# A change to a kernel

A Trainium2 kernel in Tile for eight cores. Each change is traced through the code before it is run; then its result is given, and at the end why.

## The inputs

From the reference program:

~~~python
D_MODEL = 1024
BATCH = 1
SEQ = 1024
DEPTH = 1
D_MIX = D_MODEL
SB_HEADS = 8
HEAD_DIM = 64
SB_WIDTH = SB_HEADS * HEAD_DIM
CONV_GROUPS = 8
CONV_WIDTH = D_MIX - SB_WIDTH
CONV_K = 3
SB_BLOCK = 128
N_KEYS = 128
N_EXPERTS = N_KEYS * N_KEYS
PEER_HEADS = 8
PEER_DK = 256
D_HALF = PEER_DK // 2
PEER_TOPK = 16
PEER_CHUNK = 128
EPS = 1e-6
kernel_name = "hymba_sb_conv_peer_block"
_drawn_inputs = setup_float32
def setup_float32(seed: int = 0) -> dict:
    key = jax.random.key(0)
    ks = jax.random.split(key, 14)
    f32 = jnp.float32
    nrm = lambda k, shape, s: jax.random.normal(k, shape, f32) * s
    gain = lambda k, shape: 1.0 + 0.02 * jax.random.normal(k, shape, f32)
    return {
        "x": jax.random.normal(ks[0], (BATCH, SEQ, D_MODEL), f32),
        "mix_norm_g": gain(ks[1], (DEPTH, D_MODEL)),
        "w_in": nrm(ks[2], (DEPTH, D_MODEL, 3 * SB_WIDTH + 3 * CONV_WIDTH), D_MODEL ** -0.5),
        "conv_w": nrm(ks[3], (DEPTH, CONV_K, CONV_WIDTH), 0.5),
        "conv_b": nrm(ks[4], (DEPTH, CONV_WIDTH), 0.02),
        "attn_out_g": gain(ks[5], (DEPTH, SB_WIDTH)),
        "conv_out_g": gain(ks[6], (DEPTH, CONV_WIDTH)),
        "w_out": nrm(ks[7], (DEPTH, D_MIX, D_MODEL), D_MIX ** -0.5),
        "ffn_norm_g": gain(ks[8], (DEPTH, D_MODEL)),
        "peer_wq": nrm(ks[9], (DEPTH, D_MODEL, PEER_HEADS * PEER_DK), D_MODEL ** -0.5),
        "peer_keys": nrm(ks[10], (DEPTH, 2, PEER_HEADS, N_KEYS, D_HALF), D_HALF ** -0.5),
        "peer_u": nrm(ks[11], (DEPTH, N_EXPERTS, D_MODEL), D_MODEL ** -0.5),
        "peer_v": nrm(ks[12], (DEPTH, N_EXPERTS, D_MODEL), 0.5),
        "final_norm_g": gain(ks[13], (D_MODEL,)),
    }
def setup_float32(seed=0):
    import zlib
    import numpy as np
    out = dict(_drawn_inputs(seed))
    spreads = {}
    factors = {}
    for name, (base, spread) in spreads.items():
        noise = np.random.default_rng([zlib.crc32(name.encode()), seed]).standard_normal(out[name].shape)
        drawn = base * np.exp(spread * noise) if base else spread * noise
        out[name] = __import__('jax').numpy.asarray(drawn.astype(out[name].dtype))
    for name, factor in factors.items():
        out[name] = (out[name] * factor).astype(out[name].dtype)
    return out
def setup_inputs():
    return {k: jnp.asarray(v).astype(jnp.bfloat16) for k, v in setup_float32(0).items()}
~~~

## The kernel

This version passes the check below. Lines that stand in the diff are not repeated here, as marked.

~~~python
import concourse.bass as bass
from concourse import mybir
ACT = mybir.ActivationFunctionType
OP = mybir.AluOpType
BF = mybir.dt.bfloat16
F32 = mybir.dt.float32
I32 = mybir.dt.int32
AX = mybir.AxisListType
GROUPS = [list(range(8))]
def input_shard_spec():
    return {
        "peer_u": (None, ("core_a", "core_b", "hbm"), None),
        "peer_v": (None, ("core_a", "core_b", "hbm"), None),
    }
def kernel(tc, ins, outs):
    nc = tc.nc
    x_d = ins["x"][0]
    w_in_d = ins["w_in"][0]
    w_out_d = ins["w_out"][0]
    wq_d = ins["peer_wq"][0]
    keys_d = ins["peer_keys"][0]
    u_d = ins["peer_u"][0]
    v_d = ins["peer_v"][0]
    out_d = outs[0][0]
    pid = nc.sync.partition_id()
    def exchange(out_ap, in_ap, **pat):
        with tc.collective(replica_groups=GROUPS, shared_outs=[out_ap], sems=1) as cc:
            (recv,) = cc.sems
            inc = cc.remote_dma_broadcast_einops(out_ap, in_ap, remote_sem=recv, **pat)
            cc.wait_inc(recv, inc, acquire=[out_ap])
    pers_cm = tc.sbuf_pool(name="pers", bufs=1)
    pers = pers_cm.__enter__()
    ps_cm = tc.psum_pool(name="psum", bufs=1)
# ... lines 34 to 45 stand in the diff
    nc.gpsimd.iota(di[:], [[1, 128]], base=0, channel_multiplier=-1)
    df = tmp.tile([128, 128], F32, name="df")
    nc.vector.tensor_copy(df[:], di[:])
    ident = pers.tile([128, 128], BF, name="ident")
    nc.vector.tensor_single_scalar(ident[:], df[:], 0.0, op=OP.is_equal)
    cmask = pers.tile([128, 128], BF, name="cmask")
    nc.vector.tensor_single_scalar(cmask[:], df[:], 0.0, op=OP.is_gt)
    negL = pers.tile([128, 128], BF, name="negL")
    nc.vector.tensor_scalar(negL[:], df[:], 0.0, -1.0, op0=OP.is_le, op1=OP.mult)
    bad = pers.tile([128, 128], BF, name="bad")
    nc.vector.tensor_scalar(bad[:], df[:], 0.0, -1.0e30, op0=OP.is_le, op1=OP.mult)
    negones = pers.tile([128, 128], BF, name="negones")
    nc.vector.memset(negones[:], -1.0)
    ii = pers.tile([128, 128], I32, name="ii")
    nc.gpsimd.iota(ii[:], [[1, 128]], base=0, channel_multiplier=0)
    iob = pers.tile([128, 128], BF, name="iob")
    nc.vector.tensor_copy(iob[:], ii[:])
    half2 = pers.tile([128, 2], BF, name="half2")
    nc.vector.memset(half2[:], 0.0)
    nc.vector.memset(half2[0:64, 0:1], 1.0)
    nc.vector.memset(half2[64:128, 1:2], 1.0)
    qscale = pers.tile([128, 1], F32, name="qscale")
    nc.vector.memset(qscale[0:64, :], 0.125)
    nc.vector.memset(qscale[64:128, :], 1.0)
    mhalf = pers.tile([128, 1], F32, name="mhalf")
    nc.vector.memset(mhalf[:], -0.5)
    pair = pers.tile([128, 128], F32, name="pair")
    pr2 = tmp.tile([128, 128], F32, name="pr2")
    nc.vector.tensor_single_scalar(pair[:], df[:], 0.0, op=OP.is_equal)
    for off in (64.0, -64.0):
        nc.vector.tensor_single_scalar(pr2[:], df[:], off, op=OP.is_equal)
        nc.vector.tensor_tensor(out=pair[:], in0=pair[:], in1=pr2[:], op=OP.add)
    identf = pers.tile([128, 128], F32, name="identf")
    nc.vector.tensor_single_scalar(identf[:], df[:], 0.0, op=OP.is_equal)
    iot = pers.tile([128, 128, 16], BF, name="iot")
    nc.vector.tensor_copy(iot[:], iob[:].unsqueeze(2).to_broadcast([128, 128, 16]))
    pmi = tmp.tile([128, 64], I32, name="pmi")
    nc.gpsimd.iota(pmi[:], [[0, 64]], base=0, channel_multiplier=1)
    nc.vector.tensor_single_scalar(pmi[:], pmi[:], 15, op=OP.bitwise_and)
    pmf = tmp.tile([128, 64], F32, name="pmf")
    nc.vector.tensor_copy(pmf[:], pmi[:])
    iof = tmp.tile([128, 64], F32, name="iof")
    nc.vector.tensor_copy(iof[:], ii[:, 0:64])
    nc.vector.tensor_tensor(out=pmf[:], in0=iof[:], in1=pmf[:], op=OP.subtract)
    sel = pers.tile([128, 4, 64], BF, name="sel")
    for pp in range(4):
        nc.vector.tensor_single_scalar(sel[:, pp, :], pmf[:], 16.0 * pp, op=OP.is_equal)
    tmp_cm.__exit__(None, None, None)
    ut_cm = tc.sbuf_pool(name="utp", bufs=1, side="right")
    utp = ut_cm.__enter__()
    UT = utp.tile([128, 16, 8, 128], BF, name="UT")
    xn_all = [utp.tile([128, 8, 8, 64], BF, name=f"xn_all{h}") for h in range(2)]
    xnT = [pers.tile([128, 8, 64], BF, name=f"xnT{h}") for h in range(2)]
    x1 = [pers.tile([128, 512], F32, name=f"x1_{h}") for h in range(2)]
    keysT = pers.tile([128, 16, 128], BF, name="keysT")
    fg = pers.tile([128, 512], BF, name="fg")
    gT = pers.tile([128, 28], F32, name="gT")
    def rstd(ms, scale, rows):
        t = pers.tile([128, ms.shape[1]], F32, name="rs_t", tag="rs_t", bufs=4)
        r = pers.tile([128, ms.shape[1]], F32, name="rs_r", tag="rs_r", bufs=4)
        nc.vector.tensor_scalar(t[:rows], ms, scale, 1e-6, op0=OP.mult, op1=OP.add)
        nc.gpsimd.tensor_tensor(out=r[:rows], in0=t[:rows], in1=mhalf[:rows].to_broadcast([rows, ms.shape[1]]), op=OP.pow)
# ... lines 108 to 115 stand in the diff
    fa = fa_cm.__enter__()
    selr = fa.tile([4, 4, 128], F32, name="selr")
# ... lines 118 to 124 stand in the diff
    nc.vector.memset(graw[:], 0.0)
    wS = fa.tile([128, 8, 3, 2, 64], BF, name="wS")
    w_in_v = w_in_d.rearrange("(c p) (s f) -> p c s f", p=128, s=6)
    for n in range(4):
        load_x(n)
    nc.sync.dma_start(out=graw[0:8, :], in_=ins["mix_norm_g"][0].rearrange("(r f) -> r f", r=8))
    nc.sync.dma_start(out=graw[8:16, :], in_=ins["ffn_norm_g"][0].rearrange("(r f) -> r f", r=8))
    nc.sync.dma_start(out=graw[16:24, 0:64], in_=ins["attn_out_g"][0].rearrange("(r f) -> r f", r=8))
    nc.sync.dma_start(out=graw[16:24, 64:128], in_=ins["conv_out_g"][0].rearrange("(r f) -> r f", r=8))
    nc.sync.dma_start(out=graw[24:27, 64:128], in_=ins["conv_w"][0][:, bass.ds(pid * 64, 64)])
    nc.sync.dma_start(out=graw[27:28, 64:128], in_=ins["conv_b"][:, bass.ds(pid * 64, 64)])
    for s in (0, 3, 1, 4, 2, 5):
        nc.sync.dma_start(out=wS[:, :, s % 3, s // 3, :], in_=w_in_v[:, :, s, bass.ds(pid * 64, 64)])
    for n in range(4, 8):
        load_x(n)
# ... lines 140 to 168 stand in the diff
        tp = ut_tile()
        for c in range(8):
            nc.tensor.transpose(tp[:, c, :], ust[j][:, c * 128:(c + 1) * 128], ident[:])
        if j % 2:
            nc.scalar.copy(UT[:, j], tp[:])
        else:
            nc.vector.tensor_copy(UT[:, j], tp[:])
    def keys_group(q):
        tp = ut_tile()
# ... lines 178 to 226 stand in the diff
    u = fb.tile([128, 1026], BF, name="u")
    y = fb.tile([128, 1024], F32, name="y")
# ... lines 229 to 242 stand in the diff
            zp = mm_tile()
            nc.tensor.matmul(zp[:, 0:w], lhsT=kT[0:64, j * 128:(j + 1) * 128], rhs=qT[0:64, t0:t0 + w], start=True, stop=True)
            s_ = fb.tile([128, 512], BF, name=f"sp{h}_{j}")
            nc.scalar.activation(s_[:, 0:w], zp[:, 0:w], ACT.Softplus)
# ... lines 247 to 321 stand in the diff
    V = late.tile([128, 16, 1024], BF, name="V")
# ... lines 323 to 354 stand in the diff
    B4 = [128, 8, 16, 16]
    nc.vector.tensor_tensor(out=cand[:], in0=vov[:, :, 0, :].unsqueeze(3).to_broadcast(B4), in1=vov[:, :, 1, :].unsqueeze(2).to_broadcast(B4), op=OP.add)
# ... lines 357 to 398 stand in the diff
            nc.vector.tensor_tensor(out=o1[:], in0=iot[:], in1=col(0), op=OP.is_equal)
            nc.vector.tensor_tensor(out=o1[:], in0=o1[:], in1=col(2), op=OP.mult)
            for t4 in range(4):
                wp = w_tile([128, 4, 128])
                for k in range(4):
# ... lines 404 to 424 stand in the diff
            g3 = G[:, :, pc, :].rearrange("p j (r a) -> p j r a", r=8)
            nc.vector.tensor_tensor(out=g3, in0=g3, in1=wr[q][:, :, :, o:o + 16].rearrange("p r j a -> p j r a"), op=OP.mult)
            pb = tail.tile([128, 1024], BF, name="pb", tag="pb", bufs=2)
            for dh in range(2):
                dp = mm_tile()
                for j in range(16):
                    nc.tensor.matmul(dp[:], lhsT=G[:, j, pc, :], rhs=V[:, j, dh * 512:(dh + 1) * 512], start=(j == 0), stop=(j == 15))
                if dh == 0:
                    nc.scalar.copy(pb[:, 0:512], dp[:])
                else:
                    nc.vector.tensor_copy(pb[:, 512:1024], dp[:])
            rp = tail.tile([128, 1024], BF, name="rp", tag="rp", bufs=2)
            exchange(rp[:], pb[:], rearrange="R (S a) d -> S (R a) d")
            for dh in range(2):
                nc.tensor.matmul(F[64 * dh:64 * dh + 64, :], lhsT=sel[:, pp, :], rhs=rp[:, dh * 512:(dh + 1) * 512], start=(pp == 0), stop=(pp == 3))
        nc.vector.tensor_tensor(out=x1[h][:], in0=F[:], in1=x1[h][:], op=OP.add)
# ... lines 441 to 447 stand in the diff
        nc.vector.scalar_tensor_tensor(ob[:], x1[h][:], r3[:, 0:1], fg[:], op0=OP.mult, op1=OP.mult)
        og = tail.tile([128, 8, 512], BF, name="og", tag="og", bufs=2)
        exchange(og[:], ob[:], repeat="R p d -> S p R d")
        for dh in range(2):
# ... lines 452 to 456 stand in the diff
~~~

## The check

Each version is built for the chip and then run in the instruction-level simulator with its race detector on. The run must end, and the outputs must be finite and agree with the reference within bounds. A version can fail by a data race, a semaphore race, a deadlock, NaN or inf, wrong values, a read of memory that it has not written, or a refusal by the build. The simulator fills memory that was never written with NaN and refuses most reads of bytes that still belong to an earlier tile. Tile gives a tile its slot at its first write; tiles of one tag take their slots in the order in which the code first writes them, while other ready work may be reordered; a deadlock over slots is found when the kernel is built.

## Change 1, to the kernel above

~~~diff
--- before.py
+++ after.py
@@ -34,12 +34,14 @@
     ps = ps_cm.__enter__()
     def mm_tile(shape=(128, 512), dt=F32):
         return ps.tile(list(shape), dt, name="mm", tag="mm", bufs=3)
-    def tr_tile(shape=(128, 8, 128), dt=BF):
-        return ps.tile(list(shape), dt, name="tr", tag="tr", bufs=1)
     def ut_tile(shape=(128, 8, 128), dt=BF):
         return ps.tile(list(shape), dt, name="ut", tag="ut", bufs=2)
+    def av_tile(shape=(128, 512), dt=F32):
+        return ps.tile(list(shape), dt, name="av", tag="av", bufs=1)
     def w_tile(shape=(128, 512), dt=F32):
         return ps.tile(list(shape), dt, name="wps", tag="wps", bufs=2)
+    def after(inst, target):
+        tc.add_manual_dep(inst.ins, target.ins.name, mybir.DependencyInfo(mybir.DependencyClass.Sync, mybir.DependencyReason.DATA), reason="order")
     tmp_cm = tc.sbuf_pool(name="tmp", bufs=1)
     tmp = tmp_cm.__enter__()
     di = tmp.tile([128, 128], I32, name="di")
@@ -108,8 +110,10 @@
         return r
     mid_cm = tc.sbuf_pool(name="mid", bufs=1)
     mid = mid_cm.__enter__()
-    wq = mid.tile([128, 8, 2048], BF, name="wq")
-    wout = mid.tile([128, 8, 1024], BF, name="wout")
+    wq = mid.tile([128, 8, 2048], BF, name="wq", offset=0)
+    wout = mid.tile([128, 8, 1024], BF, name="wout", offset=32768)
+    us_cm = tc.sbuf_pool(name="ustp", bufs=1, side="right")
+    us = us_cm.__enter__()
     fc_cm = tc.sbuf_pool(name="frontC", bufs=1)
     fc = fc_cm.__enter__()
     fa_cm = tc.sbuf_pool(name="frontA", bufs=1)
@@ -118,7 +122,7 @@
     nc.vector.tensor_copy(selr[:], identf[0:4, 0:4].unsqueeze(2).to_broadcast([4, 4, 128]))
     xt = []
     def load_x(n):
-        t = fa.tile([128, 1024], BF, name="xt", tag="xt", bufs=8)
+        t = mid.tile([128, 1024], BF, name=f"xt{n}", offset=2048 * n)
         nc.sync.dma_start(out=t[:], in_=x_d[n * 128:(n + 1) * 128, :])
         xt.append(t)
     graw = fc.tile([28, 128], BF, name="graw")
@@ -140,29 +144,27 @@
     u_v = u_d.rearrange("(j e) d -> j e d", e=128)
     ust = []
     def load_u(j):
-        t = fc.tile([128, 1024], BF, name="ust", tag="ust", bufs=12)
+        t = us.tile([128, 1024], BF, name="ust", tag="ust", bufs=12)
         nc.sync.dma_start(out=t[:], in_=u_v[j])
         ust.append(t)
-    for j in range(8):
-        load_u(j)
     x_own = []
     for h in range(2):
         t = fc.tile([128, 512], BF, name=f"xown{h}")
         for dh in range(2):
             nc.sync.dma_start(out=t[64 * dh:64 * dh + 64, :], in_=x_d[bass.ds(pid * 64 + 512 * h, 64), dh * 512:(dh + 1) * 512])
         x_own.append(t)
+    for j in range(6):
+        load_u(j)
     nc.sync.dma_start(out=wout[0:64], in_=w_out_d[0:512, :].rearrange("(r p) d -> p r d", p=64))
     nc.sync.dma_start(out=wout[64:128], in_=w_out_d[512:1024, :].rearrange("(r p) d -> p r d", p=64))
-    for j in range(8, 12):
+    for j in range(6, 16):
         load_u(j)
-    kraw = fc.tile([128, 16, 128], BF, name="kraw")
+    kraw = us.tile([128, 16, 128], BF, name="kraw")
     for two in range(2):
         nc.sync.dma_start(out=kraw[:, two::2, :], in_=keys_d[two].rearrange("h n d -> n h d"))
-    for j in range(12, 16):
-        load_u(j)
     wq_v = wq_d.rearrange("(c p) n -> p c n", p=128)
-    for c in range(8):
-        nc.sync.dma_start(out=wq[:, c, :], in_=wq_v[:, c, :])
+    def load_wq(c, target):
+        after(nc.sync.dma_start(out=wq[:, c, :], in_=wq_v[:, c, :]), target)
     for dh in range(2):
         nc.sync.dma_start(out=fg[64 * dh:64 * dh + 64, :], in_=ins["final_norm_g"][dh * 512:(dh + 1) * 512].unsqueeze(0).to_broadcast([64, 512]))
     def ut_group(j):
@@ -178,49 +180,66 @@
         for k in range(8):
             nc.tensor.transpose(tp[:, k, :], kraw[:, q * 8 + k, :], ident[:])
         nc.vector.tensor_copy(keysT[:, q * 8:(q + 1) * 8, :], tp[:])
-    gps = tr_tile([128, 28])
+    ms_cm = tc.manual_schedule(engines={mybir.EngineType.PE})
+    ms_cm.__enter__()
+    def warm(n):
+        wt = av_tile()
+        for k in range(n):
+            nc.tensor.matmul(wt[:], lhsT=negones[:], rhs=wsrc[:], start=True, stop=True)
+    wsrc = fa.tile([128, 512], BF, name="wsrc")
+    nc.gpsimd.memset(wsrc[:], 0.0)
+    warm(10)
+    gps = ut_tile([128, 28])
     nc.tensor.transpose(gps[:], graw[:], ident[0:28, 0:28])
     nc.vector.tensor_copy(gT[:], gps[:])
     g_mix, g_ffn, g_out = gT[:, 0:8], gT[:, 8:16], gT[:, 16:24]
-    wSg = wS
     for c in range(8):
-        nc.vector.tensor_scalar(wSg[:, c], wS[:, c], g_mix[:, c:c + 1], None, op0=OP.mult)
-    xT = fa.tile([128, 8, 1024], BF, name="xT")
+        eng = nc.vector if c % 4 != 3 else nc.gpsimd
+        eng.tensor_scalar(wS[:, c], wS[:, c], g_mix[:, c:c + 1], None, op0=OP.mult)
+    xT = mid.tile([128, 8, 1024], BF, name="xT", offset=16384)
     pj = [fc.tile([128, 1024], BF, name=f"pj{g}") for g in range(3)]
-    rb = [None, None]
-    for th in range(2):
-        ss = fa.tile([128, 4], F32, name="ss", tag="ss", bufs=2)
-        for k in range(4):
-            n = 4 * th + k
-            tp = ut_tile()
-            for c in range(8):
-                nc.tensor.transpose(tp[:, c, :], xt[n][:, c * 128:(c + 1) * 128], ident[:])
-            nc.vector.tensor_copy(xT[:, :, n * 128:(n + 1) * 128], tp[:])
-            junk = fa.tile([128, 1024], BF, name="junk", tag="junk", bufs=2)
-            nc.scalar.activation(junk[:], xt[n][:], ACT.Square, accum_out=ss[:, k:k + 1])
-        r = rstd(ss[:], 1.0 / 1024, 128)
-        rTp = tr_tile([4, 128], F32)
+    ssq = [fa.tile([128, 4], F32, name=f"ss{th}") for th in range(2)]
+    rb = [fa.tile([128, 512], F32, name=f"rb{th}") for th in range(2)]
+    def xtr(n):
+        tp = ut_tile()
+        for c in range(8):
+            nc.tensor.transpose(tp[:, c, :], xt[n][:, c * 128:(c + 1) * 128], ident[:])
+        nc.vector.tensor_copy(xT[:, :, n * 128:(n + 1) * 128], tp[:])
+        junk = fa.tile([128, 1024], BF, name="junk", tag="junk", bufs=2)
+        nc.scalar.activation(junk[:], xt[n][:], ACT.Square, accum_out=ssq[n // 4][:, n % 4:n % 4 + 1])
+    def rows(th):
+        r = rstd(ssq[th][:], 1.0 / 1024, 128)
+        rTp = ut_tile([4, 128], F32)
         nc.tensor.transpose(rTp[:], r[:], identf[:])
         rTs = fa.tile([4, 128], F32, name="rTs", tag="rTs", bufs=2)
         nc.vector.tensor_copy(rTs[:], rTp[:])
         rbp = w_tile()
         for k in range(4):
             nc.tensor.matmul(rbp[:, k * 128:(k + 1) * 128], lhsT=selr[:, k, :], rhs=rTs[:], start=True, stop=True)
-        rb = fa.tile([128, 512], F32, name="rb", tag="rb", bufs=2)
-        nc.vector.tensor_copy(rb[:], rbp[:])
+        nc.scalar.copy(rb[th][:], rbp[:])
+    def proj(th, g, mid=None):
         sl = slice(th * 512, (th + 1) * 512)
-        for g in range(3):
-            p = mm_tile()
-            for c in range(8):
-                nc.tensor.matmul(p[:], lhsT=wSg[:, c, g].rearrange("p a b -> p (a b)"), rhs=xT[:, c, sl], start=(c == 0), stop=(c == 7))
-            nc.vector.scalar_tensor_tensor(pj[g][:, sl], p[:], qscale[:, 0:1] if g == 0 else 1.0, rb[:], op0=OP.mult, op1=OP.mult)
+        p = mm_tile()
+        for c in range(8):
+            nc.tensor.matmul(p[:], lhsT=wS[:, c, g].rearrange("p a b -> p (a b)"), rhs=xT[:, c, sl], start=(c == 0), stop=(c == 7))
+        nc.vector.scalar_tensor_tensor(pj[g][:, sl], p[:], qscale[:, 0:1] if g == 0 else 1.0, rb[th][:], op0=OP.mult, op1=OP.mult)
     vt = fc.tile([128, 8, 64], BF, name="vt")
-    vps = tr_tile([128, 8, 64])
-    for n in range(8):
-        nc.tensor.transpose(vps[:, n, :], pj[2][0:64, n * 128:(n + 1) * 128], ident[0:64, 0:64])
-    nc.vector.tensor_copy(vt[:], vps[:])
-    fa_cm.__exit__(None, None, None)
-    fb_cm = tc.sbuf_pool(name="frontB", bufs=1, reuse_waits="tile")
+    def vtr(th):
+        vps = ut_tile([128, 4, 64])
+        for k in range(4):
+            n = 4 * th + k
+            nc.tensor.transpose(vps[:, k, :], pj[2][0:64, n * 128:(n + 1) * 128], ident[0:64, 0:64])
+        nc.scalar.copy(vt[:, 4 * th:4 * th + 4, :], vps[:])
+    for n in range(4):
+        xtr(n)
+    rows(0)
+    warm(8)
+    for g in range(3):
+        proj(0, g)
+        if g < 2:
+            xtr(4 + 2 * g)
+            xtr(5 + 2 * g)
+    fb_cm = tc.sbuf_pool(name="frontB", bufs=1)
     fb = fb_cm.__enter__()
     send = fb.tile([128, 1024], BF, name="send")
     hi = slice(64, 128)
@@ -229,14 +248,14 @@
     nc.vector.memset(u[hi, 0:2], 0.0)
     def conv(h):
         a, b = 512 * h, 512 * h + 512
-        nc.gpsimd.tensor_tensor(out=u[hi, a + 2:b + 2], in0=pj[1][hi, a:b], in1=pj[2][hi, a:b], op=OP.mult)
+        nc.vector.tensor_tensor(out=u[hi, a + 2:b + 2], in0=pj[1][hi, a:b], in1=pj[2][hi, a:b], op=OP.mult)
         nc.gpsimd.tensor_scalar(y[hi, a:b], u[hi, a + 2:b + 2], gT[hi, 26:27], gT[hi, 27:28], op0=OP.mult, op1=OP.add)
         nc.vector.scalar_tensor_tensor(y[hi, a:b], u[hi, a + 1:b + 1], gT[hi, 25:26], y[hi, a:b], op0=OP.mult, op1=OP.add)
         nc.vector.scalar_tensor_tensor(y[hi, a:b], u[hi, a:b], gT[hi, 24:25], y[hi, a:b], op0=OP.mult, op1=OP.add)
         nc.vector.tensor_tensor(out=send[hi, a:b], in0=y[hi, a:b], in1=pj[0][hi, a:b], op=OP.mult)
     qT, kT = pj[0], pj[1]
     sp = {}
-    for h in range(2):
+    def zs(h):
         for j in range(4 * h + 4):
             t0 = max(512 * h, 128 * j)
             w = 512 * h + 512 - t0
@@ -247,75 +266,166 @@
             if t0 == 128 * j:
                 nc.vector.tensor_tensor(out=s_[:, 0:128], in0=s_[:, 0:128], in1=cmask[:], op=OP.mult)
             sp[h, j] = (s_, t0, w)
-        conv(h)
-    a2a_in = []
-    for h in range(2):
-        op = w_tile([64, 512])
+    ats = {}
+    def logits(h, j):
         nj = 4 * h + 4
-        for j in range(nj):
-            s_, t0, w = sp[h, j]
-            lp = mm_tile()
-            diag = t0 == 128 * j
-            nc.tensor.matmul(lp[:, 0:w], lhsT=kT[0:64, j * 128:(j + 1) * 128], rhs=qT[0:64, t0:t0 + w], start=True, stop=False)
-            if diag:
-                nc.tensor.matmul(lp[:, 0:128], lhsT=ident[:], rhs=bad[:], start=False, stop=False)
-            for j2 in range(j + 1, nj):
-                s2, t2, w2 = sp[h, j2]
-                nc.tensor.matmul(lp[:, w - w2:w], lhsT=negones[:], rhs=s2[:, 0:w2], start=False, stop=False)
-            nc.tensor.matmul(lp[:, 0:w], lhsT=negL[:], rhs=s_[:, 0:w], start=False, stop=True)
-            at = fb.tile([128, 512], BF, name="at", tag="at", bufs=4)
-            nc.scalar.activation(at[:, 0:w], lp[:, 0:w], ACT.Exp)
-            nc.tensor.matmul(op[:, 512 - w:512], lhsT=vt[:, j, :], rhs=at[:, 0:w], start=(j == 0), stop=(j == nj - 1))
-        nc.vector.tensor_copy(send[0:64, h * 512:(h + 1) * 512], op[:])
+        s_, t0, w = sp[h, j]
+        lp = mm_tile()
+        nc.tensor.matmul(lp[:, 0:w], lhsT=kT[0:64, j * 128:(j + 1) * 128], rhs=qT[0:64, t0:t0 + w], start=True, stop=False)
+        if t0 == 128 * j:
+            nc.tensor.matmul(lp[:, 0:128], lhsT=ident[:], rhs=bad[:], start=False, stop=False)
+        for j2 in range(j + 1, nj):
+            s2, t2, w2 = sp[h, j2]
+            nc.tensor.matmul(lp[:, w - w2:w], lhsT=negones[:], rhs=s2[:, 0:w2], start=False, stop=False)
+        nc.tensor.matmul(lp[:, 0:w], lhsT=negL[:], rhs=s_[:, 0:w], start=False, stop=True)
+        at = fb.tile([128, 512], BF, name="at", tag="at", bufs=4)
+        nc.scalar.activation(at[:, 0:w], lp[:, 0:w], ACT.Exp)
+        ats[h, j] = at
+    avp = {}
+    def av(h, j):
+        if j == 0:
+            avp[h] = av_tile([64, 512])
+        s_, t0, w = sp[h, j]
+        nc.tensor.matmul(avp[h][:, 512 - w:512], lhsT=vt[:, j, :], rhs=ats[h, j][:, 0:w], start=(j == 0), stop=(j == 4 * h + 3))
+    rvs = []
+    def exch_o(h):
+        nc.vector.tensor_copy(send[0:64, h * 512:(h + 1) * 512], avp[h][:])
         rv = fb.tile([128, 8, 64], BF, name=f"rv{h}")
         exchange(rv[:], send[:, h * 512:(h + 1) * 512], rearrange="R p (S t) -> S p R t")
-        if h == 0:
-            for r in range(8):
-                nc.vector.tensor_scalar(wout[:, r, :], wout[:, r, :], g_out[:, r:r + 1], None, op0=OP.mult)
+        rvs.append(rv)
+    sqi = []
+    def oproj(h):
+        rv = rvs[h]
         sq = fb.tile([128, 8, 64], BF, name="sq", tag="sq", bufs=2)
-        nc.vector.tensor_tensor(out=sq[:], in0=rv[:], in1=rv[:], op=OP.mult)
-        sps = w_tile([128, 2])
-        for dh in range(2):
-            for r in range(8):
-                nc.tensor.matmul(sps[64 * dh:64 * dh + 64], lhsT=sq[:, r, :], rhs=half2[:], start=(r == 0), stop=(r == 7))
+        sqi.append(nc.vector.tensor_tensor(out=sq[:], in0=rv[:], in1=rv[:], op=OP.mult))
+        sps = ut_tile([128, 2], F32)
+        wps = [w_tile() for _ in range(2)]
+        for r in range(8):
+            for part in range(2):
+                rows_ = slice(64 * part, 64 * part + 64)
+                for dh in range(2):
+                    nc.tensor.matmul(wps[part][64 * dh:64 * dh + 64, :], lhsT=rv[rows_, r, :], rhs=wout[rows_, r, dh * 512:(dh + 1) * 512], start=(r == 0), stop=(r == 7))
+            if r == 1:
+                for dh in range(2):
+                    for r2_ in range(8):
+                        nc.tensor.matmul(sps[64 * dh:64 * dh + 64], lhsT=sq[:, r2_, :], rhs=half2[:], start=(r2_ == 0), stop=(r2_ == 7))
         rr = rstd(sps[:], 1.0 / 512, 128)
         acc = x1[h]
-        wps = [mm_tile() for _ in range(2)]
-        for r in range(8):
-            for part in range(2):
-                rows = slice(64 * part, 64 * part + 64)
-                for dh in range(2):
-                    nc.tensor.matmul(wps[part][64 * dh:64 * dh + 64, :], lhsT=rv[rows, r, :], rhs=wout[rows, r, dh * 512:(dh + 1) * 512], start=(r == 0), stop=(r == 7))
         nc.vector.scalar_tensor_tensor(acc[:], wps[0][:], rr[:, 0:1], x_own[h][:], op0=OP.mult, op1=OP.add)
         nc.vector.scalar_tensor_tensor(acc[:], wps[1][:], rr[:, 1:2], acc[:], op0=OP.mult, op1=OP.add)
+    xnf = [fb.tile([128, 512], F32, name=f"xnf{h}") for h in range(2)]
+    def fnorm(h):
+        acc = x1[h]
         junk2 = fb.tile([128, 512], BF, name="junk2", tag="junk2", bufs=2)
         ss2 = fb.tile([128, 1], F32, name="ss2", tag="ss2", bufs=2)
         nc.scalar.activation(junk2[:], acc[:], ACT.Square, accum_out=ss2[:])
-        sp2 = w_tile([128, 1])
+        sp2 = ut_tile([128, 1], F32)
         nc.tensor.matmul(sp2[:], lhsT=pair[:], rhs=ss2[:], start=True, stop=True)
         r2 = rstd(sp2[:], 1.0 / 1024, 128)
-        xnf = fb.tile([128, 512], F32, name="xnf", tag="xnf", bufs=2)
-        nc.vector.tensor_scalar(xnf[:], acc[:], r2[:, 0:1], None, op0=OP.mult)
-        tp = tr_tile([128, 4, 128], F32)
+        nc.vector.tensor_scalar(xnf[h][:], acc[:], r2[:, 0:1], None, op0=OP.mult)
+    def xntr(h):
+        tp = ut_tile([128, 4, 128], F32)
         for k in range(4):
-            nc.tensor.transpose(tp[:, k, :], xnf[:, k * 128:(k + 1) * 128], identf[:])
+            nc.tensor.transpose(tp[:, k, :], xnf[h][:, k * 128:(k + 1) * 128], identf[:])
         nc.vector.tensor_tensor(out=xnT[h][:].rearrange("p (dh k) t -> p k dh t", dh=2), in0=tp[:].rearrange("p k (dh t) -> p k dh t", dh=2), in1=g_ffn.rearrange("p (dh k) -> p k dh", dh=2).unsqueeze(3).to_broadcast([128, 4, 2, 64]), op=OP.mult)
         exchange(xn_all[h][:], xnT[h][:], repeat="R p c i -> S p R c i")
+    zs(0)
+    conv(0)
+    rows(1)
+    proj(1, 0)
+    proj(1, 1)
+    vtr(0)
+    logits(0, 0)
+    logits(0, 1)
+    proj(1, 2)
+    av(0, 0)
+    logits(0, 2)
+    av(0, 1)
+    logits(0, 3)
+    av(0, 2)
+    ut_group(0)
+    av(0, 3)
+    exch_o(0)
+    for r in range(8):
+        nc.gpsimd.tensor_scalar(wout[:, r, :], wout[:, r, :], g_out[:, r:r + 1], None, op0=OP.mult) if r % 2 else nc.vector.tensor_scalar(wout[:, r, :], wout[:, r, :], g_out[:, r:r + 1], None, op0=OP.mult)
+    zs(1)
+    conv(1)
+    vtr(1)
+    for j in range(1, 4):
+        ut_group(j)
+    logits(1, 0)
+    logits(1, 1)
+    av(1, 0)
+    oproj(0)
+    for c in range(4):
+        load_wq(c, sqi[0])
+    for j in range(2, 5):
+        logits(1, j)
+        av(1, j - 1)
+    fnorm(0)
+    for j in range(5, 8):
+        logits(1, j)
+        av(1, j - 1)
+        if j == 6:
+            xntr(0)
+    ut_group(4)
+    av(1, 7)
+    exch_o(1)
+    for j in range(5, 12):
+        ut_group(j)
+    oproj(1)
+    ut_group(12)
+    ut_group(13)
+    fnorm(1)
+    ut_group(14)
+    ut_group(15)
+    xntr(1)
+    keys_group(0)
+    keys_group(1)
     fb_cm.__exit__(None, None, None)
-    for j in range(16):
-        ut_group(j)
-    for q in range(2):
-        keys_group(q)
+    fa_cm.__exit__(None, None, None)
     fc_cm.__exit__(None, None, None)
-    qTt = pers.tile([128, 16, 128], BF, name="qTt")
-    for g in range(4):
-        p = mm_tile([128, 4, 128])
+    us_cm.__exit__(None, None, None)
+    gp_cm = tc.sbuf_pool(name="gp", bufs=1, side="right", reuse_waits="tile")
+    gp = gp_cm.__enter__()
+    G = gp.tile([128, 16, 8, 128], BF, name="G")
+    def up(h, j):
+        p = mm_tile()
+        first = None
+        for c in range(8):
+            i = nc.tensor.matmul(p[:], lhsT=UT[:, j, c, :], rhs=xn_all[h][:, :, c, :], start=(c == 0), stop=(c == 7))
+            first = first or i
+        nc.scalar.activation(G[:, j, 4 * h:4 * h + 4, :].rearrange("p q (r a) -> p r q a", r=8), p[:].rearrange("p (r q a) -> p r q a", r=8, q=4), ACT.Gelu_apprx_tanh)
+        return first
+    first_up = up(0, 0)
+    for c in range(4, 8):
+        load_wq(c, first_up)
+    for j in range(1, 6):
+        up(0, j)
+    qTt = gp.tile([128, 16, 128], BF, name="qTt")
+    sc = gp.tile([128, 16, 128], F32, name="sc")
+    sci = sc[:].bitcast(I32)
+    def qproj(g):
+        p = w_tile([128, 4, 128])
         for k in range(4):
             hc = g * 4 + k
             for h in range(2):
                 for c in range(8):
                     nc.tensor.matmul(p[:, k, h * 64:(h + 1) * 64], lhsT=wq[:, c, hc * 128:(hc + 1) * 128], rhs=xnT[h][:, c, :], start=(c == 0), stop=(c == 7))
-        nc.scalar.copy(qTt[:, g * 4:(g + 1) * 4, :], p[:])
+        nc.vector.tensor_copy(qTt[:, g * 4:(g + 1) * 4, :], p[:])
+    def scores(g):
+        p = ut_tile([128, 4, 128], F32)
+        for k in range(4):
+            hc = g * 4 + k
+            nc.tensor.matmul(p[:, k, :], lhsT=qTt[:, hc, :], rhs=keysT[:, hc, :], start=True, stop=True)
+        nc.vector.scalar_tensor_tensor(sci[:, g * 4:(g + 1) * 4, :], p[:].bitcast(I32), -128, ii[:].unsqueeze(1).to_broadcast([128, 4, 128]), op0=OP.bitwise_and, op1=OP.bitwise_or)
+    qproj(0)
+    for g in range(1, 4):
+        qproj(g)
+        scores(g - 1)
+    up(0, 6)
+    scores(3)
+    ms_cm.__exit__(None, None, None)
     mid_cm.__exit__(None, None, None)
     late_cm = tc.sbuf_pool(name="late", bufs=1, reuse_waits="tile")
     late = late_cm.__enter__()
@@ -323,32 +433,27 @@
     v_v = v_d.rearrange("(j e) d -> e j d", e=128)
     for j in range(0, 16, 4):
         nc.sync.dma_start(out=V[:, j:j + 4, :], in_=v_v[:, j:j + 4, :])
-    ws = [late.tile([128, 128, 32], BF, name="ws", tag="ws", bufs=2) for _ in range(4)]
-    sc = late.tile([128, 16, 128], F32, name="sc")
-    sci = sc[:].bitcast(I32)
-    vals = late.tile([128, 16, 16], F32, name="vals")
-    for g in range(4):
-        p = mm_tile([128, 4, 128])
-        for k in range(4):
-            hc = g * 4 + k
-            nc.tensor.matmul(p[:, k, :], lhsT=qTt[:, hc, :], rhs=keysT[:, hc, :], start=True, stop=True)
-        nc.vector.scalar_tensor_tensor(sci[:, g * 4:(g + 1) * 4, :], p[:].bitcast(I32), -128, ii[:].unsqueeze(1).to_broadcast([128, 4, 128]), op0=OP.bitwise_and, op1=OP.bitwise_or)
+    wrt = [late.tile([128, 8, 16, 32], BF, name="wr", tag="wr", bufs=2) for _ in range(4)]
+    rt_cm = tc.sbuf_pool(name="routing", bufs=1, reuse_waits="tile")
+    rtp_ = rt_cm.__enter__()
+    ws = [rtp_.tile([128, 128, 32], BF, name="ws", tag="ws", bufs=2) for _ in range(4)]
+    vals = rtp_.tile([128, 16, 16], F32, name="vals")
     for hc in range(16):
         nc.vector.max(out=vals[:, hc, 0:8], in_=sc[:, hc, :])
         nc.vector.match_replace(out=sc[:, hc, :], in_to_replace=vals[:, hc, 0:8], in_values=sc[:, hc, :], imm_value=-3.0e38)
         nc.vector.max(out=vals[:, hc, 8:16], in_=sc[:, hc, :])
     vv = vals[:].rearrange("p (h two) k -> p h two k", two=2)
-    vi = late.tile([128, 16, 16], I32, name="vi")
+    vi = rtp_.tile([128, 16, 16], I32, name="vi")
     nc.vector.tensor_single_scalar(vi[:], vals[:].bitcast(I32), 127, op=OP.bitwise_and)
     viv = vi[:].rearrange("p (h two) k -> p h two k", two=2)
-    i1s = late.tile([128, 8, 16], I32, name="i1s")
+    i1s = rtp_.tile([128, 8, 16], I32, name="i1s")
     nc.vector.tensor_single_scalar(i1s[:], viv[:, :, 0, :], 7, op=OP.logical_shift_left)
-    cand = late.tile([128, 8, 16, 16], F32, name="cand")
+    cand = rtp_.tile([128, 8, 16, 16], F32, name="cand")
     ci2 = sc[:].rearrange("p x n -> p (x n)").bitcast(I32)
     ci4 = ci2.rearrange("p (h a b) -> p h a b", h=8, a=16)
-    off = late.tile([128, 16], F32, name="off")
+    off = rtp_.tile([128, 16], F32, name="off")
     nc.vector.tensor_copy(off[:], vals[:, :, 3])
-    vo = late.tile([128, 16, 16], F32, name="vo")
+    vo = rtp_.tile([128, 16, 16], F32, name="vo")
     nc.vector.tensor_tensor(out=vo[:], in0=vals[:], in1=off[:].unsqueeze(2).to_broadcast([128, 16, 16]), op=OP.subtract)
     vov = vo[:].rearrange("p (h two) k -> p h two k", two=2)
     nc.vector.tensor_single_scalar(vov[:, :, 0, :], vov[:, :, 0, :], 1.0 / 64, op=OP.add)
@@ -357,42 +462,42 @@
     nc.vector.tensor_tensor(out=ci4, in0=i1s[:].unsqueeze(3).to_broadcast(B4), in1=viv[:, :, 1, :].unsqueeze(2).to_broadcast(B4), op=OP.bitwise_or)
     cf = cand[:].rearrange("p h a b -> p (h a b)").bitcast(I32)
     nc.vector.scalar_tensor_tensor(cf, cf, -16384, ci2, op0=OP.bitwise_and, op1=OP.bitwise_or)
-    best = late.tile([128, 8, 16], F32, name="best")
+    best = rtp_.tile([128, 8, 16], F32, name="best")
     for hh in range(8):
         cv = cand[:, hh].rearrange("p a b -> p (a b)")
         nc.vector.max(out=best[:, hh, 0:8], in_=cv)
         nc.vector.match_replace(out=cv, in_to_replace=best[:, hh, 0:8], in_values=cv, imm_value=-3.0e38)
         nc.vector.max(out=best[:, hh, 8:16], in_=cv)
     bi = best[:].bitcast(I32)
-    r1i = late.tile([128, 128], I32, name="r1i")
-    r2i = late.tile([128, 128], I32, name="r2i")
+    r1i = rtp_.tile([128, 128], I32, name="r1i")
+    r2i = rtp_.tile([128, 128], I32, name="r2i")
     bif = bi.rearrange("p h k -> p (h k)")
     nc.vector.tensor_scalar(r1i[:], bif, 7, 127, op0=OP.logical_shift_right, op1=OP.bitwise_and)
     nc.vector.tensor_single_scalar(r2i[:], bif, 127, op=OP.bitwise_and)
-    rt = late.tile([128, 3, 128], BF, name="rt")
+    rt = rtp_.tile([128, 3, 128], BF, name="rt")
     nc.vector.tensor_copy(rt[:, 0, :], r1i[:])
     nc.vector.tensor_copy(rt[:, 1, :], r2i[:])
-    ex = late.tile([128, 8, 16], F32, name="ex")
+    ex = rtp_.tile([128, 8, 16], F32, name="ex")
     nc.vector.tensor_tensor(out=ex[:], in0=best[:], in1=best[:, :, 0:1].to_broadcast([128, 8, 16]), op=OP.subtract)
-    th_ = late.tile([128, 8, 16], F32, name="th_")
+    th_ = rtp_.tile([128, 8, 16], F32, name="th_")
     nc.scalar.activation(th_[:], ex[:], ACT.Tanh, scale=0.5)
     nc.vector.tensor_scalar(ex[:], th_[:], -1.0, 1.0, op0=OP.mult, op1=OP.add)
     nc.vector.reciprocal(ex[:], ex[:])
     nc.vector.scalar_tensor_tensor(ex[:], th_[:], 1.0, ex[:], op0=OP.add, op1=OP.mult)
-    sm = late.tile([128, 8], F32, name="sm")
+    sm = rtp_.tile([128, 8], F32, name="sm")
     nc.vector.tensor_reduce(out=sm[:], in_=ex[:], axis=AX.X, op=OP.add)
     nc.vector.reciprocal(sm[:], sm[:])
     nc.vector.tensor_tensor(out=rt[:, 2, :].rearrange("p (h k) -> p h k", h=8), in0=ex[:], in1=sm[:].unsqueeze(2).to_broadcast([128, 8, 16]), op=OP.mult)
     rtp = ut_tile([128, 3, 128])
     for k in range(3):
         nc.tensor.transpose(rtp[:, k, :], rt[:, k, :], ident[:])
-    rT = late.tile([128, 3, 128], BF, name="rT")
+    rT = rtp_.tile([128, 3, 128], BF, name="rT")
     nc.vector.tensor_copy(rT[:], rtp[:])
     wr = []
     for q in range(4):
         for t16 in range(2):
-            o2 = late.tile([128, 128, 16], BF, name="o2", tag="o2", bufs=2)
-            o1 = late.tile([128, 128, 16], BF, name="o1", tag="o1", bufs=2)
+            o2 = rtp_.tile([128, 128, 16], BF, name="o2", tag="o2", bufs=2)
+            o1 = rtp_.tile([128, 128, 16], BF, name="o1", tag="o1", bufs=2)
             tsl = slice(q * 32 + t16 * 16, q * 32 + t16 * 16 + 16)
             col = lambda k: rT[:, k, tsl].unsqueeze(1).to_broadcast([128, 128, 16])
             nc.vector.tensor_tensor(out=o2[:], in0=iot[:], in1=col(1), op=OP.is_equal)
@@ -404,21 +509,18 @@
                     nc.tensor.matmul(wp[:, k, :], lhsT=o2[:, :, t4 * 4 + k], rhs=o1[:, :, t4 * 4 + k], start=True, stop=True)
                 tb = t16 * 16 + t4 * 4
                 nc.scalar.copy(ws[q][:, :, tb:tb + 4].rearrange("p i t -> p t i"), wp[:])
-        wrq = late.tile([128, 8, 16, 32], BF, name="wr", tag="wr", bufs=2)
+        wrq = wrt[q]
         exchange(wrq[:].rearrange("p r j t -> p r (j t)"), ws[q][:].rearrange("p (s j) t -> p s (j t)", s=8), rearrange="R p S x -> S p R x")
         wr.append(wrq)
-    G = late.tile([128, 16, 8, 128], BF, name="G")
+    rt_cm.__exit__(None, None, None)
     for h in range(2):
         for j in range(16):
-            p = mm_tile()
-            for c in range(8):
-                nc.tensor.matmul(p[:], lhsT=UT[:, j, c, :], rhs=xn_all[h][:, :, c, :], start=(c == 0), stop=(c == 7))
-            nc.scalar.activation(G[:, j, 4 * h:4 * h + 4, :].rearrange("p q (r a) -> p r q a", r=8), p[:].rearrange("p (r q a) -> p r q a", r=8, q=4), ACT.Gelu_apprx_tanh)
-    ut_cm.__exit__(None, None, None)
-    tail_cm = tc.sbuf_pool(name="tail", bufs=1, side="right", reuse_waits="tile")
+            if h or j > 6:
+                up(h, j)
+    tail_cm = tc.sbuf_pool(name="tail", bufs=1, reuse_waits="tile")
     tail = tail_cm.__enter__()
     for h in range(2):
-        F = w_tile()
+        F = av_tile()
         for pp in range(4):
             pc = h * 4 + pp
             q, o = pc // 2, (pc % 2) * 16
@@ -441,7 +543,7 @@
         junk3 = tail.tile([128, 512], BF, name="junk3", tag="junk3", bufs=2)
         ss3 = tail.tile([128, 1], F32, name="ss3", tag="ss3", bufs=2)
         nc.scalar.activation(junk3[:], x1[h][:], ACT.Square, accum_out=ss3[:])
-        sp3 = tr_tile([128, 1], F32)
+        sp3 = ut_tile([128, 1], F32)
         nc.tensor.matmul(sp3[:], lhsT=pair[:], rhs=ss3[:], start=True, stop=True)
         r3 = rstd(sp3[:], 1.0 / 1024, 128)
         ob = tail.tile([128, 512], BF, name="ob", tag="ob", bufs=2)
@@ -452,5 +554,7 @@
             nc.sync.dma_start(out=out_d[h * 512:(h + 1) * 512, dh * 512:(dh + 1) * 512].rearrange("(r i) d -> i r d", r=8), in_=og[64 * dh:64 * dh + 64])
     tail_cm.__exit__(None, None, None)
     late_cm.__exit__(None, None, None)
+    gp_cm.__exit__(None, None, None)
+    ut_cm.__exit__(None, None, None)
     ps_cm.__exit__(None, None, None)
     pers_cm.__exit__(None, None, None)
~~~

### Trace

1. Hunks in order.
- PSUM tags become mm 3, ut 2, av 1, wps 2; `tr` goes; `after` adds a Sync edge.
- `wq`, `wout`, `xt{n}`, `xT` get explicit offsets in `mid`; `ust` and `kraw` go to a right-side pool `us`.
- The `load_u` order changes, and `load_wq` waits on a target.
- The front becomes functions under a PE manual schedule, with warm-up matmuls and some work moved between engines.
- `fb` is opened beside `fa` instead of over it.
- `G`, `qTt`, `sc` go to `gp` (right); seven `up(0, j)` groups run early.
- Routing tiles move to `rtp_`; `tail` moves to the left over them; `F` uses `av`.

2. PSUM: 3+2+1+2 = 8 banks, and every shape fits 2048 bytes (`[128,8,128]` BF, `[128,4,128]` F32). The skill's PSUM page gives eight banks per partition, so the count is exact and legal.

3. Space in the front, in bytes per partition, small tiles rounded to 32.
- pers: five masks 1280, ii 512, iob 256, three small 96, pair and identf 1024, iot 4096, sel 512, xnT 2048, x1 4096, keysT 4096, fg 1024, gT 128, rstd tiles 256 = 19424.
- mid: 32768+16384 = 49152.
- fc: 256+2048+6144+1024 = 9472.
- fa: 2048+6144+1024+64+4096+4096+1024 = 18496.
- fb: send 2048, u 2080, y 4096, sp 12288, at 4096, rv 2048, sq 2048, xnf 4096, junk2 2048, ss2 64 = 34912.
- Left 131456. Right: UT 32768 + xn_all 16384 + ust 24576 + kraw 4096 = 77824.
- Total 209280, against about 212,800. It fits with about 3,500 spare.

4. Space during routing. late: V 32768 + wr 16384 = 49152. rtp_: ws 16384, vals, vi and vo 3072, i1s 512, cand 8192, off 64, best, r1i and r2i 1536, rt and rT 1536, ex and th_ 1024, sm 32, o1 and o2 16384 = 48736. Left with pers is 117312. Right: 49152 + G 32768 + qTt 4096 + sc 8192 = 94208. The sum is 211520, so about 1,300 bytes remain. Tail (about 29 KiB) replaces the larger routing pool.

5. Overlay in `mid`: `wq[:, c, :]` occupies bytes 4096c to 4096c+4095. `xt{n}` fills 0–16383 and `xT` 16384–32767. So c = 0..3 overwrites xt and c = 4..7 overwrites xT. Do the edges cover every reader?
- xt readers are the PE transposes and the ACT Square. `load_wq(c, sqi[0])` waits on `sq = rv*rv` of h = 0.
- rv needs `exch_o(0)`, hence `av(0,3)`, which follows xtr(4..7) and `rows(1)` in the fixed PE order. The `rows(1)` transpose needs `rstd(ssq[1])`, so the Squares of xt 4..7 are finished; `rows(0)` does the same for 0..3.
- xT is read only by `proj` on PE. `proj(1, 2)` precedes `av(0, 0)`, hence also `up(0, 0)`; the skill's TensorE page says matmuls start and complete in program order. c = 4..7 waits on `first_up`.
- The direction of `add_manual_dep(inst.ins, target.ins.name, ...)` reads as inst depending on target: the target is already created and is given by name. The opposite direction would be a cycle, but nothing printed suggests it.
- wq is read only in `qproj`, after the loads. The overlay is ordered, whether or not the pool adds waits of its own.

6. PE order against slots; could an earlier PE instruction need a later one?
- av: the warm tiles have no readers. `avp[0]` is released by the copy in `exch_o(0)`, whose inputs end at `av(0,3)`; `avp[1]` starts at `av(1,0)`, later.
- wps: `rbp` is released by the rb copy. `oproj(0)` takes both slots; its scalar_tensor_tensor needs sps, written at r == 1 of the same loop. `oproj(1)` and `qproj` come later.
- mm: `proj(0,g)` drains need rb[0] from `rows(0)`; `proj(1,g)` need rb[1] from `rows(1)`. Both precede. logits drain into `at`, four slots with at most two or three live.
- ut: each drain is a copy that needs nothing later on PE.
No cycle appears.

7. ust has 12 slots for 16 loads. `load_u(12)` needs `ut_group(0)`, and 13..15 need `ut_group(1..3)`. Even if the sync queue kept code order and carried the exchanges, ut_group(0..3) all precede `oproj(0)`, the first PE consumer of an exchange. kraw and fg follow without harm, so this cannot lock.

8. Data of the reordered front.
- `zs(0)` uses tokens 0–511 from `proj(0, ·)`. `logits(0, j)` reads only `sp[0, *]`. `zs(1)`, `vtr(1)` and `conv(1)` follow `proj(1, ·)`.
- `vtr(0)` fills vt 0..3 before `av(0,0)`; `vtr(1)` fills 4..7 before `av(1,4)`.
- av starts at j = 0 with width 512, so the whole row is set before narrower adds.
- In `oproj`, part 0 and part 1 are different row tiles, and they write `wps[0]` and `wps[1]`, different banks. dh picks partitions 0 or 64. sps has its own bank, so its start does not clear the others' bits.
- wout scaling covers r = 0..7 over both engines and stands before `oproj(0)`.

9. Operands. GpSimd gets SBUF only: `wS[:, c]`, odd `wout`, the `wsrc` memset. conv's first multiply on Vector has both inputs at partition 64, one quadrant. The `scores` operation has one PSUM input plus `ii`. fp32 transposes write F32 and bf16 ones BF. wsrc and negones are written before `warm`.

10. `gp` lies over `us` and, being larger, over the top of the former `fb` (right side starts at about 118,600, fb reached 131456). Between them, the first writes of the `gp` tiles need ust and kraw released; their transposes precede `up(0,0)` on PE. Under `reuse_waits="tile"` a `gp` tile waits only for the users of the fb tiles on its own bytes. How the builder tracks this across sides is not printed, but tracking by address is Tile's ordinary duty. Fixed PE order is not blocked: every fb reader is fed by earlier PE work.

11. Tail now lies over routing; is there a loop through wr? pb waits for ws. ws[2] is released by the q = 2 exchange into `wrt[2]`, which needs `wrt[0]` released by the multiplies of pc 0 and 1. Those multiplies read G and wr only, with no tail tile. Pc 1's multiply stands after pc 0's pb copy in the code, but ready work may pass it, and PE's manual schedule has ended. Likewise `wrt[3]` needs pc 2 and 3. dp tiles may hold mm meanwhile, but routing uses wps and the remaining `up` calls come earlier in mm order. No cycle.

12. Coverage of up: (0,0..5), (0,6), then `if h or j > 6`: 7..15 and all of h = 1. That is 32 groups, each once. F on av has one slot: h = 1 waits for the final add of h = 0, which needs only h = 0 work.

13. Weighing: no certain fault was found. The riskiest new access is the wq load over xt and xT, closed by `load_wq(c, sqi[0])` and `load_wq(c, first_up)`. Remaining doubts are the tight space, the cross-side reuse and the tail-over-routing order. The forecast is a pass.

Verdict before the run: it passes the check (chance of passing: 73 in 100).

### Result

The version passed the check.

## Why change 1 passed

A near version read memory that it had not written, or went out of bounds:

~~~text
concourse.bass_interp.WorkerFailure: Worker process crashed during simulation: 1 (exit code 1), 2 (exit code 1), 3 (exit code 1), 4 (exit code 1), 5 (exit code 1), 6 (exit code 1), 7 (exit code 1), 8 (exit code 1)
Worker 1 raised RuntimeError: Attempt to read data for sbuf tensor rb1_295 (id: 76) accessed memory that's uninitialized
(The other workers' errors are in this exception's `raised`, and on stderr.)
~~~

From that version to this one:

~~~diff
--- before.py
+++ after.py
@@ -331,7 +331,7 @@
         exchange(xn_all[h][:], xnT[h][:], repeat="R p c i -> S p R c i")
     zs(0)
-    proj(1, 0)
     conv(0)
     rows(1)
+    proj(1, 0)
     proj(1, 1)
     vtr(0)
~~~

The place where it could most easily have broken is the new call order. `rb[1]` is written by `nc.scalar.copy(rb[th][:], rbp[:])` inside `rows(1)`. It is read by the drain in `proj(1, g)`, the `nc.vector.scalar_tensor_tensor(pj[g][:, sl], ...)` that takes `rb[th][:]`. Before the change one loop body held both, with the copy into `rb` above the projections. As separate functions, only the calls order them.

The deciding rule comes from the code and the message: Tile makes a read wait for a write that the code has already issued, so a read placed before the only write has nothing to wait for. Here `rows(1)` stands before `proj(1, 0)`, `proj(1, 1)` and `proj(1, 2)`, and every drain gets its dependency.

The near version put `proj(1, 0)` before `conv(0)` and `rows(1)`. Its drain then read the second `rb` tile before anything had filled it, and the message names `rb1_295` as "uninitialized". `conv(0)` also changed place relative to `proj(1, 0)`, but it reads only the first halves of `pj`, which `proj(0, g)` had already written, and never touches `rb`.

On a chip. No chip run of this version is shown, and a pass in the simulator leaves that open.

The trace in hindsight. Step 6 decided it: "`proj(1,g)` need rb[1] from `rows(1)`". Three side remarks are false.
- Step 6, "each drain is a copy": on `ut`, `sps` and `sp2` drain through `rstd`, and `xntr` and `scores` through vector arithmetic. None needs later PE work.
- Step 4, "Tail (about 29 KiB)": 28736 bytes, 28.1 KiB.
- Step 5, "The opposite direction would be a cycle": with the edges reversed, `sq` and the first matmul of `up(0, 0)` would wait for the `wq` loads, and nothing in the printed code makes those loads need either of them. The reversed edges would only leave the overlay to the waits that Tile adds for tiles placed with `offset=`.

The space sums in steps 3 and 4 recount to 209280 and 211520.

Steps 5 (edge direction), 10 (reuse across sides) and 11 (reordering past the `pb` copy) rested on guesses about the builder. The pass settles for this build and simulator that the space fits, that no slot deadlock is found and that the reuse raises no error. Step 13 ranked the `wq` overlay riskiest; the near run concerns `rb` instead.

To carry over. When a loop body is split into functions that are called in a new interleaving, list for each tile shared between them the call that writes it, and check that this call stands before every reading call in the code.
